# A change to a kernel

A Trainium2 kernel in Tile. Each change is traced through the code before it is run; then its result is given, and at the end why.

## The reference

~~~python
import numpy as np
def setup_inputs():
    batch = 8
    seq_len = 2048
    n_heads = 8
    d_head = 64
    return {
        "x": np.random.randn(batch, seq_len, n_heads, d_head).astype(np.float32),
        "cos": np.random.randn(seq_len, d_head // 2).astype(np.float32),
        "sin": np.random.randn(seq_len, d_head // 2).astype(np.float32),
    }
def reference(x: np.ndarray, cos: np.ndarray, sin: np.ndarray) -> np.ndarray:
    x1 = x[..., : x.shape[-1] // 2]
    x2 = x[..., x.shape[-1] // 2 :]
    cos = cos[None, :, None, :]
    sin = sin[None, :, None, :]
    out1 = x1 * cos - x2 * sin
    out2 = x1 * sin + x2 * cos
    return np.concatenate([out1, out2], axis=-1)
import numpy as _np_drawn
_drawn = setup_inputs
def setup_inputs():
    _np_drawn.random.seed(90595198)
    return _drawn()
~~~

## The kernel

This version passes the check below.

~~~python
import dataclasses
from contextlib import ExitStack
import concourse.bass as bass
import concourse.tile as tile
from concourse import bass_utils, mybir
from concourse._compat import with_exitstack
@with_exitstack
def kernel_body(
    ctx: ExitStack,
    tc: tile.TileContext,
    x: bass.AP,
    cos: bass.AP,
    sin: bass.AP,
    out: bass.AP,
):
    nc = tc.nc
    keep = tc.keep_in_program_order
    f32 = mybir.dt.float32
    PSUM = bass.MemoryType.PSUM
    B, S, H, D = x.shape
    Dh = D // 2
    P = 128
    HD = H * D
    R = S // P
    ROW = R * HD
    UNIT = 4 * HD
    NBUF = 5
    C = 512
    last = B - 1
    xv = x.rearrange("b (q r) h d -> b q (r h d)", q=P)
    ov = out.rearrange("b (q r) h d -> b q (r h d)", q=P)
    cos_src = cos.rearrange("(q r) d -> q r d", q=P)
    sin_src = sin.rearrange("(q r) d -> q r d", q=P)
    pool = ctx.enter_context(tc.tile_pool(name="sb", bufs=1))
    psum = ctx.enter_context(tc.tile_pool(name="ps", bufs=1, space=PSUM))
    def sb(name, shape):
        return pool.tile([P] + shape, f32, tag=name, name=name)
    cos_sb = sb("cos_sb", [R, Dh])
    sin_sb = sb("sin_sb", [R, Dh])
    sgn = sb("sgn", [R, 2, Dh])
    eye = sb("eye", [P])
    neye = sb("neye", [P])
    xts = [sb(f"xt{i}", [ROW]) for i in range(NBUF)]
    t2 = sb("t2", [4 * UNIT])
    t1 = psum.tile([P, UNIT], f32, tag="t1", name="t1")
    cos_ps = psum.tile([P, R, Dh], f32, tag="cp", name="cos_ps")
    sin_ps = psum.tile([P, R, Dh], f32, tag="sp", name="sin_ps")
    o = psum.tile([P, 2 * C], f32, tag="o", name="o")
    class Count:
        def __init__(self, name):
            self.sem = nc.alloc_semaphore(name)
            self.n = 0
        def by(self, ins, n=1):
            ins.then_inc(self.sem, n)
            self.n += n
            return self, self.n
    def wait(engine, point):
        engine.wait_ge(point[0].sem, point[1])
    crit = tc.tile_critical(no_gpsimd_drain=True)
    crit.__enter__()
    dve, prod, mm, act = (Count(n) for n in ("dve", "prod", "mm", "act"))
    pair = [Count(f"pair{i}") for i in range(4)]
    landed = {}
    stored = {}
    read = [None] * 4
    known = {"gpsimd": set(), "vector": set()}
    def load(b):
        parts = [(0, 4), (4, 4), (8, 8)] if b == 0 else [(0, R)]
        if b >= NBUF:
            for point in stored[b - NBUF]:
                wait(nc.sync, point)
        for lo, n in parts:
            cols = slice(lo * HD, (lo + n) * HD)
            ins = nc.sync.dma_start(out=xts[b % NBUF][:, cols], in_=xv[b, :, cols])
            point = Count(f"ld{b}_{lo}").by(ins, 16)
            for r in range(lo, lo + n):
                landed[(b, r)] = point
            if b == 0 and lo == 0:
                cos_in = Count("cos_in").by(nc.sync.dma_start(out=cos_sb, in_=cos_src), 16)
        return cos_in if b == 0 else None
    def store(b, lo, n, needs):
        engine = nc.sync if b == last else nc.scalar
        for point in needs:
            wait(engine, point)
        cols = slice(lo * HD, (lo + n) * HD)
        ins = engine.dma_start(out=ov[b, :, cols], in_=xts[b % NBUF][:, cols])
        stored.setdefault(b, []).append(Count(f"st{b}_{lo}").by(ins, 16))
    sin_in = Count("sin_in").by(nc.scalar.dma_start(out=sin_sb, in_=sin_src), 16)
    cos_in = load(0)
    for b in range(1, NBUF):
        load(b)
    wait(nc.gpsimd, prod.by(nc.gpsimd.memset(eye, 0.0)))
    eye_done = prod.by(
        nc.gpsimd.affine_select(
            out=eye,
            in_=eye,
            compare_op=mybir.AluOpType.not_equal,
            fill=1.0,
            base=0,
            pattern=[[-1, P]],
            channel_multiplier=1,
        )
    )
    wait(nc.scalar, sin_in)
    nsin_done = act.by(nc.scalar.mul(sgn[:, :, 0, :], sin_sb, -1.0))
    wait(nc.scalar, cos_in)
    cos_done = act.by(nc.scalar.copy(cos_ps, cos_sb))
    sgn_done = act.by(nc.scalar.copy(sgn[:, :, 1, :], sin_sb))
    sin_done = act.by(nc.scalar.copy(sin_ps, sin_sb))
    wait(nc.scalar, eye_done)
    neye_done = act.by(nc.scalar.mul(neye, eye, -1.0))
    def repeat(table, n):
        dims = [table.ap[0][:], table.ap[1][:], [0, n]] + [d[:] for d in table.ap[2:]]
        return dataclasses.replace(table, ap=dims)
    def region(b, lo, n):
        return xts[b % NBUF][:, lo * HD : (lo + n) * HD]
    def products(buf, n):
        return t2[:, buf * UNIT : buf * UNIT + n * HD]
    def sines(b, lo, n, buf, count):
        xt = region(b, lo, n)
        if read[buf]:
            wait(nc.gpsimd, read[buf])
        if landed[(b, lo)] not in known["gpsimd"]:
            known["gpsimd"].add(landed[(b, lo)])
            wait(nc.gpsimd, landed[(b, lo)])
        if (b, lo) == (0, 0):
            xu = xt.rearrange("p (g u d) -> p g u d", u=2, d=Dh)
            tu = products(buf, n).rearrange("p (g u d) -> p g u d", u=2, d=Dh)
            for u, tab in ((1, sin_sb), (0, sgn[:, :, 0, :])):
                wait(nc.gpsimd, sin_in if u else nsin_done)
                done = count.by(
                    nc.gpsimd.tensor_mul(
                        out=tu[:, :, u, :].rearrange("p (r h) d -> p r h d", h=H),
                        in0=xu[:, :, 1 - u, :].rearrange("p (r h) d -> p r h d", h=H),
                        in1=repeat(tab[:, lo : lo + n, :], H),
                    )
                )
            wait(nc.gpsimd, sgn_done)
            return done
        x5 = xt.rearrange("p (r h u d) -> p r h u d", r=n, h=H, u=2)
        swapped = dataclasses.replace(
            x5, offset=x5.offset + Dh, ap=[d[:] for d in x5.ap[:3]] + [[-Dh, 2], x5.ap[4][:]]
        )
        return count.by(
            nc.gpsimd.tensor_mul(
                out=products(buf, n).rearrange("p (r h u d) -> p r h u d", r=n, h=H, u=2),
                in0=swapped,
                in1=repeat(sgn[:, lo : lo + n], H),
            )
        )
    def times(out, table, b, lo, n):
        return nc.vector.tensor_mul(
            out=out.rearrange("p (r k d) -> p r k d", r=n, d=Dh),
            in0=region(b, lo, n).rearrange("p (r k d) -> p r k d", r=n, d=Dh),
            in1=repeat(table[:, lo : lo + n, :], 2 * H),
        )
    t1_read = cos_done
    self_known = 0
    copied = neye_done
    def vector_waits(*points):
        nonlocal self_known
        for point in points:
            if point in known["vector"] or (point[0] is dve and point[1] <= self_known):
                continue
            if point[0] is dve:
                self_known = point[1]
            wait(nc.vector, point)
    def on_vector(b, lo, n, buf):
        nonlocal t1_read
        sines(b, lo, n, buf, pair[buf])
        vector_waits(landed[(b, lo)], t1_read)
        known["vector"].add(landed[(b, lo)])
        wait(nc.vector, pair[buf].by(times(t1[:, : n * HD], cos_ps, b, lo, n)))
        t1_read = read[buf] = dve.by(
            nc.vector.tensor_add(out=region(b, lo, n), in0=t1[:, : n * HD], in1=products(buf, n))
        )
        return t1_read
    def on_tensor(b, lo, n, buf, crossed=False):
        nonlocal copied
        if crossed:
            vector_waits(landed[(b, lo)], *read[buf : buf + n // 4], sin_done)
            made = dve.by(times(products(buf, n), sin_ps, b, lo, n))
            vector_waits(made)
        else:
            made = sines(b, lo, n, buf, prod)
            wait(nc.vector, made)
        known["vector"].add(landed[(b, lo)])
        wait(nc.tensor, dve.by(times(region(b, lo, n), cos_ps, b, lo, n)))
        for j in range(0, n, 2):
            wait(nc.tensor, copied)
            cs = slice(j * HD, (j + 2) * HD)
            xj, tj = region(b, lo, n)[:, cs], products(buf, n)[:, cs]
            pattern = "p (u g d) -> p u g d" if crossed else "p (g u d) -> p g u d"
            if crossed:
                xu = xj.rearrange("p (g u d) -> p u g d", u=2, d=Dh)
                tu = tj.rearrange("p (g u d) -> p u g d", u=2, d=Dh)
            for k in range(2):
                oc = o[:, k * C : (k + 1) * C]
                xk = xu[:, k] if crossed else xj[:, k * C : (k + 1) * C]
                tk = tu[:, 1 - k] if crossed else tj[:, k * C : (k + 1) * C]
                nc.tensor.matmul(oc, eye, xk, start=True, stop=False)
                sign = neye if crossed and k == 0 else eye
                ins = nc.tensor.matmul(oc, sign, tk, start=False, stop=True)
            summed = mm.by(ins)
            wait(nc.scalar, summed)
            out = xu if crossed else xj
            src = o.rearrange("p (u g d) -> p u g d", u=2, d=Dh) if crossed else o
            copied = act.by(nc.scalar.copy(out, src))
            read[buf + j // 4] = summed
        return copied
    wait(nc.tensor, eye_done)
    for b in range(B):
        if b == 0:
            plan = [("A", 0, 4, 0), ("B", 4, 4, 2), ("B", 8, 4, 3), ("A", 12, 4, 1)]
            shares = [(0, 4), (4, 4), (12, 4), (8, 4)]
        elif b == last:
            plan = [("B", 0, 4, 2), ("A", 4, 4, 0), ("A", 8, 4, 1), ("A", 12, 4, 0)]
            shares = [(0, 8), (8, 4), (12, 4)]
        elif b % 2:
            plan = [("C", 0, 8, 0), ("A", 8, 4, 2), ("A", 12, 4, 3)]
            shares = [(0, R)]
        else:
            plan = [("B", 0, 4, 2), ("A", 4, 4, 0), ("B", 8, 4, 3), ("A", 12, 4, 1)]
            shares = [(0, R)]
        done = {}
        for kind, lo, n, buf in plan:
            point = on_vector(b, lo, n, buf) if kind == "A" else on_tensor(b, lo, n, buf, kind == "C")
            for r in range(lo, lo + n):
                done[r] = point
            while shares and all(r in done for r in range(shares[0][0], sum(shares[0]))):
                s0, sn = shares.pop(0)
                needs = {}
                for r in range(s0, s0 + sn):
                    count, v = done[r]
                    needs[count] = max(v, needs.get(count, 0))
                store(b, s0, sn, needs.items())
        if b + NBUF <= last:
            load(b + NBUF)
    for b in range(last + 1 - NBUF, B):
        for point in stored[b]:
            wait(nc.sync, point)
    crit.__exit__(None, None, None)
_INS = ['x', 'cos', 'sin']
_OUTS = [((8, 2048, 8, 64), 'float32')]
def kernel(**inputs):
    import numpy as _np
    import concourse.bacc as _bacc
    import concourse.tile as _tile
    from concourse import mybir as _mybir
    from concourse.bass_utils import run_bass_kernel_spmd as _run
    nc = _bacc.Bacc("TRN2", target_bir_lowering=False, num_devices=1)
    arrays, args = {}, []
    for name in _INS:
        a = _np.ascontiguousarray(inputs[name])
        if a.dtype.kind in "iu":
            a = a.astype(_np.int64)
        arrays[f"in_{name}_dram"] = a
        args.append(nc.dram_tensor(f"in_{name}_dram", a.shape, _mybir.dt.from_np(a.dtype), kind="ExternalInput").ap())
    for i, (shape, dtype) in enumerate(_OUTS):
        dt = _mybir.dt.from_np(_np.dtype(dtype))
        args.append(nc.dram_tensor(f"out_{i}_dram", shape, dt, kind="ExternalOutput").ap())
    with _tile.TileContext(nc) as tc:
        kernel_body(tc, *args)
    r = _run(nc, [arrays], core_ids=[0])
    got = tuple(r.results[0][f"out_{i}_dram"] for i in range(len(_OUTS)))
    return got[0]
~~~

## The check

Each version is built for the chip and then run in the instruction-level simulator with its race detector on. The run must end, and the outputs must be finite and agree with the reference within bounds. A version can fail by a data race, a semaphore race, a deadlock, NaN or inf, wrong values, a read of memory that it has not written, or a refusal by the build. The simulator fills memory that was never written with NaN and refuses most reads of bytes that still belong to an earlier tile. Tile gives a tile its slot at its first write; tiles of one tag take their slots in the order in which the code first writes them, while other ready work may be reordered; a deadlock over slots is found when the kernel is built.

## Change 1, to the kernel above

~~~diff
--- before.py
+++ after.py
@@ -41,11 +41,12 @@
     eye = sb("eye", [P])
     neye = sb("neye", [P])
     xts = [sb(f"xt{i}", [ROW]) for i in range(NBUF)]
-    t2 = sb("t2", [4 * UNIT])
-    t1 = psum.tile([P, UNIT], f32, tag="t1", name="t1")
+    RING = 18
+    t2 = sb("t2", [RING * HD])
+    t1 = psum.tile([P, 5 * HD], f32, tag="t1", name="t1")
     cos_ps = psum.tile([P, R, Dh], f32, tag="cp", name="cos_ps")
     sin_ps = psum.tile([P, R, Dh], f32, tag="sp", name="sin_ps")
-    o = psum.tile([P, 2 * C], f32, tag="o", name="o")
+    o = psum.tile([P, HD], f32, tag="o", name="o")
     class Count:
         def __init__(self, name):
             self.sem = nc.alloc_semaphore(name)
@@ -59,13 +60,28 @@
     crit = tc.tile_critical(no_gpsimd_drain=True)
     crit.__enter__()
     dve, prod, mm, act = (Count(n) for n in ("dve", "prod", "mm", "act"))
-    pair = [Count(f"pair{i}") for i in range(4)]
+    pairs = [Count(f"pair{i}") for i in range(3)]
     landed = {}
     stored = {}
-    read = [None] * 4
-    known = {"gpsimd": set(), "vector": set()}
+    read = [None] * RING
+    known = {}
+    def need(engine, *points):
+        for count, v in points:
+            if v > known.get((engine, count), 0):
+                known[(engine, count)] = v
+                engine.wait_ge(count.sem, v)
+    head = 0
+    def place(n):
+        nonlocal head
+        if head + n > RING:
+            head = 0
+        at, head = head, head + n
+        before = {}
+        for p in filter(None, read[at : at + n]):
+            before[p[0]] = max(p[1], before.get(p[0], 0))
+        return at, list(before.items())
     def load(b):
-        parts = [(0, 4), (4, 4), (8, 8)] if b == 0 else [(0, R)]
+        parts = [(0, 5), (5, 5), (10, 6)] if b == 0 else [(0, R)]
         if b >= NBUF:
             for point in stored[b - NBUF]:
                 wait(nc.sync, point)
@@ -89,7 +105,7 @@
     cos_in = load(0)
     for b in range(1, NBUF):
         load(b)
-    wait(nc.gpsimd, prod.by(nc.gpsimd.memset(eye, 0.0)))
+    need(nc.gpsimd, prod.by(nc.gpsimd.memset(eye, 0.0)))
     eye_done = prod.by(
         nc.gpsimd.affine_select(
             out=eye,
@@ -104,6 +120,8 @@
     wait(nc.scalar, sin_in)
     nsin_done = act.by(nc.scalar.mul(sgn[:, :, 0, :], sin_sb, -1.0))
     wait(nc.scalar, cos_in)
+    wait(nc.scalar, landed[(0, 0)])
+    known[(nc.vector, landed[(0, 0)][0])] = 16
     cos_done = act.by(nc.scalar.copy(cos_ps, cos_sb))
     sgn_done = act.by(nc.scalar.copy(sgn[:, :, 1, :], sin_sb))
     sin_done = act.by(nc.scalar.copy(sin_ps, sin_sb))
@@ -114,20 +132,17 @@
         return dataclasses.replace(table, ap=dims)
     def region(b, lo, n):
         return xts[b % NBUF][:, lo * HD : (lo + n) * HD]
-    def products(buf, n):
-        return t2[:, buf * UNIT : buf * UNIT + n * HD]
-    def sines(b, lo, n, buf, count):
+    def products(at, n):
+        return t2[:, at * HD : (at + n) * HD]
+    def sines(b, lo, n, count):
+        at, before = place(n)
         xt = region(b, lo, n)
-        if read[buf]:
-            wait(nc.gpsimd, read[buf])
-        if landed[(b, lo)] not in known["gpsimd"]:
-            known["gpsimd"].add(landed[(b, lo)])
-            wait(nc.gpsimd, landed[(b, lo)])
+        need(nc.gpsimd, *before, landed[(b, lo)])
         if (b, lo) == (0, 0):
             xu = xt.rearrange("p (g u d) -> p g u d", u=2, d=Dh)
-            tu = products(buf, n).rearrange("p (g u d) -> p g u d", u=2, d=Dh)
+            tu = products(at, n).rearrange("p (g u d) -> p g u d", u=2, d=Dh)
             for u, tab in ((1, sin_sb), (0, sgn[:, :, 0, :])):
-                wait(nc.gpsimd, sin_in if u else nsin_done)
+                need(nc.gpsimd, sin_in if u else nsin_done)
                 done = count.by(
                     nc.gpsimd.tensor_mul(
                         out=tu[:, :, u, :].rearrange("p (r h) d -> p r h d", h=H),
@@ -135,19 +150,15 @@
                         in1=repeat(tab[:, lo : lo + n, :], H),
                     )
                 )
-            wait(nc.gpsimd, sgn_done)
-            return done
+            need(nc.gpsimd, sgn_done)
+            return at, done
         x5 = xt.rearrange("p (r h u d) -> p r h u d", r=n, h=H, u=2)
         swapped = dataclasses.replace(
             x5, offset=x5.offset + Dh, ap=[d[:] for d in x5.ap[:3]] + [[-Dh, 2], x5.ap[4][:]]
         )
-        return count.by(
-            nc.gpsimd.tensor_mul(
-                out=products(buf, n).rearrange("p (r h u d) -> p r h u d", r=n, h=H, u=2),
-                in0=swapped,
-                in1=repeat(sgn[:, lo : lo + n], H),
-            )
-        )
+        out = products(at, n).rearrange("p (r h u d) -> p r h u d", r=n, h=H, u=2)
+        ins = nc.gpsimd.tensor_mul(out=out, in0=swapped, in1=repeat(sgn[:, lo : lo + n], H))
+        return at, count.by(ins)
     def times(out, table, b, lo, n):
         return nc.vector.tensor_mul(
             out=out.rearrange("p (r k d) -> p r k d", r=n, d=Dh),
@@ -155,76 +166,66 @@
             in1=repeat(table[:, lo : lo + n, :], 2 * H),
         )
     t1_read = cos_done
-    self_known = 0
     copied = neye_done
-    def vector_waits(*points):
-        nonlocal self_known
-        for point in points:
-            if point in known["vector"] or (point[0] is dve and point[1] <= self_known):
-                continue
-            if point[0] is dve:
-                self_known = point[1]
-            wait(nc.vector, point)
-    def on_vector(b, lo, n, buf):
-        nonlocal t1_read
-        sines(b, lo, n, buf, pair[buf])
-        vector_waits(landed[(b, lo)], t1_read)
-        known["vector"].add(landed[(b, lo)])
-        wait(nc.vector, pair[buf].by(times(t1[:, : n * HD], cos_ps, b, lo, n)))
-        t1_read = read[buf] = dve.by(
-            nc.vector.tensor_add(out=region(b, lo, n), in0=t1[:, : n * HD], in1=products(buf, n))
-        )
+    turn = 0
+    def on_vector(b, lo, n):
+        nonlocal t1_read, turn
+        pair = pairs[turn]
+        turn = (turn + 1) % len(pairs)
+        at, _ = sines(b, lo, n, pair)
+        need(nc.vector, landed[(b, lo)], t1_read)
+        wait(nc.vector, pair.by(times(t1[:, : n * HD], cos_ps, b, lo, n)))
+        t1_read = dve.by(
+            nc.vector.tensor_add(out=region(b, lo, n), in0=t1[:, : n * HD], in1=products(at, n))
+        )
+        read[at : at + n] = [t1_read] * n
         return t1_read
-    def on_tensor(b, lo, n, buf, crossed=False):
+    def on_tensor(b, lo, n, crossed=False):
         nonlocal copied
         if crossed:
-            vector_waits(landed[(b, lo)], *read[buf : buf + n // 4], sin_done)
-            made = dve.by(times(products(buf, n), sin_ps, b, lo, n))
-            vector_waits(made)
+            at, before = place(n)
+            need(nc.vector, landed[(b, lo)], *before, sin_done)
+            need(nc.vector, dve.by(times(products(at, n), sin_ps, b, lo, n)))
         else:
-            made = sines(b, lo, n, buf, prod)
-            wait(nc.vector, made)
-        known["vector"].add(landed[(b, lo)])
+            at, made = sines(b, lo, n, prod)
+            need(nc.vector, made)
+            known[(nc.vector, landed[(b, lo)][0])] = 16
         wait(nc.tensor, dve.by(times(region(b, lo, n), cos_ps, b, lo, n)))
-        for j in range(0, n, 2):
+        xt, prods = region(b, lo, n), products(at, n)
+        if crossed:
+            xu, tu = (a.rearrange("p (g u d) -> p g u d", u=2, d=Dh) for a in (xt, prods))
+            groups = [slice(j * 2 * H, (j + 1) * 2 * H) for j in range(n // 2)]
+            work = [(xu[:, g, u], tu[:, g, 1 - u], eye if u else neye) for g in groups for u in range(2)]
+        else:
+            cols = [slice(j * HD, (j + 1) * HD) for j in range(n)]
+            work = [(xt[:, c], prods[:, c], eye) for c in cols]
+        for xj, tj, sign in work:
             wait(nc.tensor, copied)
-            cs = slice(j * HD, (j + 2) * HD)
-            xj, tj = region(b, lo, n)[:, cs], products(buf, n)[:, cs]
-            pattern = "p (u g d) -> p u g d" if crossed else "p (g u d) -> p g u d"
-            if crossed:
-                xu = xj.rearrange("p (g u d) -> p u g d", u=2, d=Dh)
-                tu = tj.rearrange("p (g u d) -> p u g d", u=2, d=Dh)
-            for k in range(2):
-                oc = o[:, k * C : (k + 1) * C]
-                xk = xu[:, k] if crossed else xj[:, k * C : (k + 1) * C]
-                tk = tu[:, 1 - k] if crossed else tj[:, k * C : (k + 1) * C]
-                nc.tensor.matmul(oc, eye, xk, start=True, stop=False)
-                sign = neye if crossed and k == 0 else eye
-                ins = nc.tensor.matmul(oc, sign, tk, start=False, stop=True)
-            summed = mm.by(ins)
+            nc.tensor.matmul(o, eye, xj, start=True, stop=False)
+            summed = mm.by(nc.tensor.matmul(o, sign, tj, start=False, stop=True))
             wait(nc.scalar, summed)
-            out = xu if crossed else xj
-            src = o.rearrange("p (u g d) -> p u g d", u=2, d=Dh) if crossed else o
-            copied = act.by(nc.scalar.copy(out, src))
-            read[buf + j // 4] = summed
+            src = o.rearrange("p (g d) -> p g d", d=Dh) if crossed else o
+            copied = act.by(nc.scalar.copy(xj, src))
+            read[at : at + n] = [summed] * n
         return copied
     wait(nc.tensor, eye_done)
     for b in range(B):
+        shares = [(0, R)]
         if b == 0:
-            plan = [("A", 0, 4, 0), ("B", 4, 4, 2), ("B", 8, 4, 3), ("A", 12, 4, 1)]
-            shares = [(0, 4), (4, 4), (12, 4), (8, 4)]
+            plan = [("A", 0, 5), ("A", 5, 5), ("B", 10, 1), ("A", 11, 5)]
+            shares = [(0, 5), (5, 5), (10, 6)]
         elif b == last:
-            plan = [("B", 0, 4, 2), ("A", 4, 4, 0), ("A", 8, 4, 1), ("A", 12, 4, 0)]
-            shares = [(0, 8), (8, 4), (12, 4)]
-        elif b % 2:
-            plan = [("C", 0, 8, 0), ("A", 8, 4, 2), ("A", 12, 4, 3)]
-            shares = [(0, R)]
+            plan = [("A", 0, 5), ("A", 5, 5), ("A", 10, 4), ("A", 14, 2)]
+            shares = [(0, 10), (10, 4), (14, 2)]
+        elif b in (1, 3):
+            plan = [("C", 0, 6), ("A", 6, 5), ("A", 11, 5)]
+        elif b in (2, 4):
+            plan = [("B", 0, 6), ("A", 6, 5), ("A", 11, 5)]
         else:
-            plan = [("B", 0, 4, 2), ("A", 4, 4, 0), ("B", 8, 4, 3), ("A", 12, 4, 1)]
-            shares = [(0, R)]
+            plan = [("B", 0, 1), ("A", 1, 5), ("A", 6, 5), ("A", 11, 5)]
         done = {}
-        for kind, lo, n, buf in plan:
-            point = on_vector(b, lo, n, buf) if kind == "A" else on_tensor(b, lo, n, buf, kind == "C")
+        for kind, lo, n in plan:
+            point = on_vector(b, lo, n) if kind == "A" else on_tensor(b, lo, n, kind == "C")
             for r in range(lo, lo + n):
                 done[r] = point
             while shares and all(r in done for r in range(shares[0][0], sum(shares[0]))):
@@ -238,7 +239,7 @@
             load(b + NBUF)
     for b in range(last + 1 - NBUF, B):
         for point in stored[b]:
-            wait(nc.sync, point)
+            wait(nc.gpsimd, point)
     crit.__exit__(None, None, None)
 _INS = ['x', 'cos', 'sin']
 _OUTS = [((8, 2048, 8, 64), 'float32')]
~~~

### Trace

1. Hunks in order.
 - Tiles: `t2` becomes `[RING * HD]` with 18 rows, `t1` becomes 5 rows, `o` becomes one row.
 - Helpers: four `pair` semaphores become three `pairs`; `read` gets one entry per ring row; `need` and `place` appear; batch 0 loads as (0,5), (5,5), (10,6).
 - Prelude: ACT also waits for `landed[(0, 0)]`, and `known` records that for VectorE.
 - `sines`, `products`, `on_vector`, `on_tensor`: slots come from `place`, `pairs` is taken by `turn`, and TensorE works one 512-column group at a time in `o`.
 - Plans and shares are new; the last waits move from sync to gpsimd.

2. SBUF space. The five `xt` take 5 x 32768 = 163840 bytes and `t2` takes 18 x 2048 = 36864. `cos_sb` and `sin_sb` take 4096 together, `sgn` 4096, `eye` and `neye` 1024. The sum is 209920 bytes, 205 KiB. The Trainium skill's SBUF page gives about 208 KiB usable, so it fits by about 2,900 bytes.

3. PSUM space and banks. `t1` is 10 KiB, 5 banks; `cos_ps`, `sin_ps` and `o` take one each, 8 in all. `t1` is touched only by VectorE. `cos_ps` is read after `t1_read = cos_done`, and `sin_ps` after `sin_done`. `o` alternates TensorE and ACT: `wait(nc.tensor, copied)` precedes each group and `wait(nc.scalar, summed)` each copy. No collision is left open.

4. Does skipping VectorE's wait for the first load leave a race? ACT executes `wait(nc.scalar, landed[(0, 0)])` before the copy that gives `cos_done`, and VectorE waits for `cos_done` in `need(nc.vector, landed[(b, lo)], t1_read)`. The order is transitive through ACT, which closes it. Parts of batch 0 also match the plan: rows 10 and 11 share the load (10,6), rows 0-4 and 5-9 have their own.

5. Crossed groups. For 6 rows there are three slices of 16 `g`, each with u = 0 and 1, so operands are [P,16,32], 512 columns, one bank. u=0 sums x1 cos and minus x2 sin, using `tu[:, g, 1]` and `neye`; u=1 sums x2 cos and x1 sin. ACT writes only `xu[:, g, u]`, which the other half does not read. `start=True` is on the first matmul of each group. The values agree with the reference.

6. Ring placement, run by hand with `head`.
 - b0: A at 0-4, A at 5-9, B at 10, A at 11-15.
 - b1: C needs 6 rows; 16+6 > 18, so 0-5; A 6-10; A 11-15. b2, b3 and b4 have the same slots.
 - b5: B at 16; A wraps to 0-4; A 5-9; A 10-14.
 - b6: B at 15; 16+5 > 18, so A 0-4; A 5-9; A 10-14.
 - b7: 15+5 > 18, so A 0-4; A 5-9; A(4) 10-13; A(2) 14-15.
 Each reuse waits on `before`, which carries the last reader of every row in the slot. For TensorE blocks the last `summed` covers all rows, since the skill says matmuls complete in program order. The data in `t2` is safe.

7. The `pairs` semaphores. Each A block has GpSimd increment its pair (twice for the first block), then VectorE increments it by `times`, and VectorE waits for the sum before the add. Two engines increment one semaphore, so a later GpSimd increment must not arrive before VectorE's wait for the earlier block has passed; otherwise it stands in for VectorE's own increment. The question is whether the ring wait gives that order at every reuse.

8. Pair turns, A blocks numbered from 0. b0: 0,1,2. b1: pairs 0,1. b2: 2,0. b3: 1,2. b4: 0,1. b5: 2,0,1. b6: 2,0,1. b7: 2,0,1,2.
 - b1's first A (pair 0) occupies 6-10 and waits for the dve point of b0's second A, later than b0's first. Covered.
 - b1's second A (pair 1) comes after that same wait. Covered.
 - b2 to b4: each A waits for the previous batch's A in its slot, which is later than the prior user of its pair. For instance b2's second A (pair 0) waits for b1's second A, after b1's first.
 - b5's first A (pair 2): the prior user is b3's second A, whose dve point GpSimd already waited for at b4's second A. Its second A (pair 0) has rows 6-9 from b4's first A, the prior user. Its third (pair 1) has rows 11-14 from b4's second. Covered.
 - b6 and the first three A blocks of b7 each reuse exactly the slot of the prior user of their pair. Covered.

9. The last A of b7, `("A", 14, 2)`, has index 20, pair 2; the prior user is b7's first A, index 17. Its slot is 14-15: row 14 was last read by b6's third A (a dve point), row 15 by b6's B (an mm point). Neither comes after b7's first A. GpSimd's remaining waits before this multiply are those of b7's earlier blocks: adds of b6's first, second and third A, and the b7 load. None is a VectorE point inside b7.

10. What this permits: let pair 2 stand at v before b7. `pair.by(times(...))` for b7's first A makes VectorE wait for v+2. GpSimd's first b7 multiply gives v+1. Once b6's third add is done, GpSimd may run the blocks at 10-13 and 14-15, giving v+2 while VectorE's `times` of b7's first A is still in flight. VectorE's wait is then met by the wrong increment, and the add reads `t1` without its producer ordered. Can GpSimd's program order close this? It places only GpSimd work before the increment, not VectorE's wait. Does VectorE's order? Its b7 `times` starts after b6's third add, the same point that frees GpSimd. So nothing orders them.

11. Timing: after b6's third add GpSimd still has 2048 and 1024 elements to do and VectorE 2560. The skill puts GpSimd about twice as slow per element, so the values would probably come out right. That is a likely duration and not an order, and the passing code gated every `pair[buf]` reuse by `read[buf]`.

12. Remaining places. Loads wait on all stores of batch b, emitted earlier. Every wait names a point emitted earlier in the code, so no cycle arises. The final waits on gpsimd cover `stored` for batches 3 to 7; earlier ones are waited by loads. `known` keeps maxima per engine and count, and `landed` marked after `made` is transitive through GpSimd.

13. Weighing: space, data in the ring, banks and arithmetic close. One hole is left: pair 2 is reused inside b7 with three semaphores and four A blocks, while slot 14-15 orders the last block only after b6. The forecast is a semaphore race reported at that wait; the doubt is whether the detector judges by order or by the times of the run.

Verdict before the run: it fails with a semaphore race (chance of passing: 23 in 100).

### Result

The version failed with a semaphore race.

~~~text
SemaphoreRace: DVE (I-423) waits for semaphore $106 pair2 >= 12, which can be met by Pool (I-418) (incremented it to 11), DVE (I-421) (incremented it to 12) and also by Pool (I-418) (incremented it to 11), Pool (I-441) (incremented it to 13): on hardware the wait may pass after either.
~~~

## Trying a fix

Steps 9 and 10 found it. DVE (I-423) waits for pair2 >= 12 for b7's first A; Pool (I-418) and DVE (I-421) supply 11 and 12, while Pool (I-441), the `("A", 14, 2)` multiply, can stand in. GpSimd must wait for the pair's previous add.

~~~diff
--- before.py
+++ after.py
@@ -169,8 +169,10 @@
     copied = neye_done
     turn = 0
+    freed = {}
     def on_vector(b, lo, n):
         nonlocal t1_read, turn
         pair = pairs[turn]
         turn = (turn + 1) % len(pairs)
+        need(nc.gpsimd, freed.get(pair, (dve, 0)))
         at, _ = sines(b, lo, n, pair)
         need(nc.vector, landed[(b, lo)], t1_read)
@@ -180,4 +182,5 @@
         )
         read[at : at + n] = [t1_read] * n
+        freed[pair] = t1_read
         return t1_read
     def on_tensor(b, lo, n, crossed=False):
~~~

Each `dve` point in `freed` follows VectorE's wait on that pair, so GpSimd's next increment is ordered after it at every reuse. `need` drops waits already known, and a first use has value 0. The added wait names an earlier point, so it forms no cycle; space is unchanged. The remaining risk is another fault behind this one, such as in the moved final waits, but the other semaphores each have one incrementing engine or one DMA. Chance of passing: 90 in 100.

The patched version passed the check.

The run confirms that the added wait closes the race; the patched version was not run on a chip. It is a cure: GpSimd's last multiply gives up its overlap with VectorE's work on batch 7's first `A`. Elsewhere it adds at most an earlier `dve` wait in front of a later one. "GpSimd must wait" is too strong: a semaphore whose previous user's add GpSimd has already awaited would also do.

## Why change 1 failed

By the checker's message, a wait must be met by one set of increments only. An increment that the wait does not count is safe when ordered after the wait or after the counted ones. In the passing kernel `pair[buf]` belonged to a slot, and `wait(nc.gpsimd, read[buf])` ordered its reuse. A chip is exposed too: the Trainium skill's VectorE page measures stale reads between unordered VectorE instructions.

The trace in hindsight. Steps 9 and 10 decided it: the block at rows 14-15 waits on no add of batch 7.

Step 8 is false in one phrase: "the first three A blocks of b7 each reuse exactly the slot". The third takes rows 10-13, while batch 6's third took 10-14; the ordering conclusion there still holds. Step 7 is stricter than the rule in its "must not arrive before VectorE's wait": a later GpSimd increment ordered after VectorE's own counted increment cannot stand in for it, even if the wait has not yet passed.

The result settles step 13's doubt: the checker judges by order, since it objected though its own run counted 11, 12, 13. The patched version passed, so no second fault lay behind this one in the check.

To carry over. When semaphores rotate separately from buffer slots, check for each reuse that the new increment is ordered after the previous user's wait, or after the increments that this wait counts; count the blocks of the plan that uses the rotation most often, where a small last block can land in an old slot.
